# A change to a kernel

A Trainium2 kernel in raw Bass. Each change is traced through the code before it is run; then its result is given, and at the end why.

## The inputs

From the reference program:

~~~python
D_MODEL = 1024
BATCH = 1
SEQ = 256
DEPTH = 1
GLA_HEADS = 4
GLA_DK = 64
GLA_DV = 128
GLA_GATE_RANK = 16
GLA_GATE_TEMP = 16.0
GLA_CHUNK = 64
SWA_HEADS = 8
SWA_KV_HEADS = 2
SWA_HEAD_DIM = 64
SWA_WINDOW = 128
SWA_BLOCK = 128
PEER_HEADS = 8
PEER_N_KEYS = 128
PEER_N_EXPERTS = PEER_N_KEYS * PEER_N_KEYS
PEER_QUERY_DIM = 256
PEER_TOPK = 16
PEER_TOKEN_BLOCK = 128
RMS_EPS = 1e-6
GLA_QK_WIDTH = GLA_HEADS * GLA_DK
GLA_WIDTH = GLA_HEADS * GLA_DV
SWA_WIDTH = SWA_HEADS * SWA_HEAD_DIM
SWA_KV_WIDTH = SWA_KV_HEADS * SWA_HEAD_DIM
MIX_WIDTH = GLA_WIDTH + SWA_WIDTH
IN_WIDTH = 2 * GLA_QK_WIDTH + GLA_WIDTH + GLA_GATE_RANK + GLA_WIDTH + SWA_WIDTH + 2 * SWA_KV_WIDTH
DEPTH_2 = 2
N_HEADS = 8
HEAD_DIM = D_MODEL // N_HEADS
Q_LORA = 256
KV_LORA = 128
IDX_HEADS = 8
IDX_DIM = 64
IDX_TOPK_MAX = 256
N_KV_GROUPS = 2
HEADS_PER_GROUP = N_HEADS // N_KV_GROUPS
CMP_LEN = 32
CMP_STRIDE = 16
CMP_HID = 256
SLC_BLK = 64
N_SLC_MAX = 16
WIN = 512
D_FF = 4 * D_MODEL
Q_BLK = 128
def setup_inputs(seed=0):
    out = dict(first_inputs(seed))
    for name, value in second_inputs(seed + 1).items():
        if name != "x":
            out[name + "_2"] = value
    return out
def setup_inputs(seed=0):
    import zlib
    import numpy as np
    out = dict(_drawn_inputs(seed))
    spreads = {}
    factors = {'norm2_g': 3.291,
     'b_gla_alpha': 2.944,
     'gla_norm_g': 3.818,
     'swa_norm_g': 3.269,
     'g_attn_2': 2.708,
     'g_mlp_2': 15.709,
     'a_g_q_lat_2': 3.11,
     'a_g_kv_lat_2': 8.0,
     'a_g_k_idx_2': 3.164,
     'g_kv_shared_2': 200.0,
     'cmp_pos_k_2': 28.37,
     'g_final_2': 175.449,
     'cmp_pos_v_2': 64.0}
    for name, (base, spread) in spreads.items():
        noise = np.random.default_rng([zlib.crc32(name.encode()), seed]).standard_normal(out[name].shape)
        drawn = base * np.exp(spread * noise) if base else spread * noise
        out[name] = __import__('jax').numpy.asarray(drawn.astype(out[name].dtype))
    for name, factor in factors.items():
        out[name] = (out[name] * factor).astype(out[name].dtype)
    return out
~~~

## The kernel

This version passes the check below. Parts that the changes do not touch are left out, as marked.

~~~python
from contextlib import ExitStack
import concourse.bass as bass
from concourse import mybir
ALU = mybir.AluOpType
ACT = mybir.ActivationFunctionType
F32 = mybir.dt.float32
BF16 = mybir.dt.bfloat16
F32R = mybir.dt.float32r
U32 = mybir.dt.uint32
I32 = mybir.dt.int32
AX = mybir.AxisListType.X
P = 128
T = 256
TT = T // P
D = 1024
C = D // P
# ... lines 17 to 25 left out
PH, NKEY, TOPK = 8, 128, 16
NH, HD = 8, 128
IH, IDIM, ITOP = 8, 64, 64
QL = 256
NB = 32
CL, CS, NCMP = 32, 16, 15
HID = 256
# ... lines 33 to 39 stand in the diff
    SLOT[_name] = _n
    _n += _k
NSLOT = _n
MOD = 6 * C
ARING = 4
GATED_FROM = 40
GROUPS = T // 4
_USES = [("w_in", 18), ("w_out", 8), ("peer_q", 16), ("peer_u", 128), ("a_in", 4), ("q_idx", 2), ("a_o", 8),
         ("mlp0", 32), ("kv", 12), ("b_in", 8), ("b_o", 8), ("mlp1", 32)]
USE, _n = {}, 0
for _name, _k in _USES:
    USE[_name] = _n
# ... lines 52 to 66 left out
BODY = 8
_COLS = [("b_ada", 48), ("n1", 8), ("n2", 8), ("b_alpha", 2), ("gla_g", 4), ("swa_g", 4), ("fin", 8),
         ("attn", 16), ("mlp", 16), ("q_lat", 2), ("kv_lat", 1), ("k_idx", 1), ("kv_sh", 8), ("fin2", 8),
         ("pos_k", 32), ("pos_v", 32)]
COL, _n = {}, 0
for _name, _k in _COLS:
    COL[_name] = _n
    _n += _k
NCOL = _n
NORMS = ["n1", "gla", "swa", "n2", "fin", "attn0", "lat", "mlp0", "attn1", "mlp1", "fin2"]
NORM = {n: i + 1 for i, n in enumerate(NORMS)}
SQUARED = {n: i + 1 for i, n in enumerate(n for n in NORMS if n not in ("mlp0", "attn1", "mlp1"))}
def attention_units():
    units = [("swa", tt, j + 4 * half, 0, True, True) for tt in range(TT) for j in range(4) for half in range(2)]
    units += [("dsa", tt, h, 0, True, True) for tt in range(TT) for h in range(NH)]
    units += [("nsa", tt, h, b, b == 0, b == 1) for tt in range(TT) for h in range(NH) for b in range(2)]
    return units
UNITS = attention_units()
SPAN = {k: (min(i for i, u in enumerate(UNITS) if u[0] == k), 1 + max(i for i, u in enumerate(UNITS) if u[0] == k))
        for k in ("swa", "dsa", "nsa")}
OUTNO = []
for _u in UNITS:
    OUTNO.append((OUTNO[-1] if OUTNO else -1) + (1 if _u[4] else 0))
SEMS = """c_loaded x_loaded cols_loaded small_loaded xn_ready h_scaled h_chunks h2_sq h2_sum h2_scaled h2_hi h2_lo consts_made casts_made c_silu ada_used chain_dve chain_act chain_pool slots_used evacs alr_psum
alr_copied z_psum squares sums roots normed la_parts ex_ready ex_done gla_ops kl_psum kl_copied gla_scores
# ... lines 92 to 98 stand in the diff
cmp_t_copied out_ready out_stored""".split()
def build(nc, xT_d, c_d, cols_d, ada_d, weights_d, small_d, alpha_d, keys_d, relb_d, onehot_d, sinks_d, out_d):
    ctx = ExitStack()
    with ctx:
# ... lines 103 to 122 left out
        XT = sb("XT", [P, C, T])
        Xh, Xl = sb("Xh", [P, C, T], F32R), sb("Xl", [P, C, T], F32R)
        scr = sb("scr", [P, 2 * D])
        sq = sb("sq", [P, C, T])
        R = sb("R", [P, 3 * T])
        tk = sb("tk", [P, 2304])
        ones = sb("ones", [P, P])
# ... lines 130 to 132 left out
        cols = sb("cols", [P, NCOL])
        mod = sb("mod", [P, 48])
        gain = sb("gain", [P, 2 * C])
        eps = sb("eps", [P, 1])
        stats = sb("stats", [P, 16])
# ... lines 138 to 202 left out
        qT, oT = area("back", NH, T), area("back", NH, T)
        small = area("back", C, 32)
        cq, ckv, ki = area("back", 2, T), area("back", T), area("back", T)
        qi, qa = area("back", 4, T), area("back", NH, T)
        ckvT = area("back", TT, P)
# ... lines 208 to 212 left out
        HS = area("back", C, T)
# ... lines 214 to 227 left out
        HTb = area("back", C, T)
        act_h, act_l = area_r("act_h", 4, T), area_r("act_l", 4, T)
        pacc = ctx.enter_context(nc.psum_tensor("pacc", [P, C, T], F32))
        paccf = pacc[:, :, :].rearrange("p a b -> p (a b)")
        pu = ctx.enter_context(nc.psum_tensor("pu", [P, 2, 512], F32))
        pm = ctx.enter_context(nc.psum_tensor("pm", [P, 512], F32))
        pn = ctx.enter_context(nc.psum_tensor("pn", [P, 512], F32))
        iota_ps = paccf[:, 3 * 512:3 * 512 + P]
        row_dram = nc.dram_tensor("bias_row", (NH, P, BROW), F32, kind="Internal").ap()
        def slot(n):
            return ring[:, n % RING, :]
        def column(name, i=0):
            return cols[:, COL[name] + i:COL[name] + i + 1]
        def strided(view, dims):
            a = view.ap
            return bass.AP(tensor=view.tensor, offset=view.offset, ap=[list(a[0])] + [list(d) for d in dims])
# ... lines 244 to 246 left out
        def score_psum(u):
            return (pm[:, 0:T], pn[:, 0:T], pu[:, 0, 0:T], pu[:, 1, 0:T])[u % 4]
# ... lines 249 to 251 left out
        for wide in (scr, tk, early_h, early_l, kp.rearrange("p a b -> p (a b)")):
            first_rows += [wide[:, k * D:(k + 1) * D] for k in range(2)]
        first_rows += [rs.rearrange("p a b -> p (a b)"), vg.rearrange("p a b c -> p (a b c)")]
        def mod_row(n):
            return first_rows[n] if n < 2 * C else aring[:, n % ARING, :]
        def row_bank(h):
            return paccf[:, h % 2 * 512:(h % 2 + 1) * 512]
        def entry(e):
# ... lines 260 to 265 stand in the diff
            return paccf[:, (512, 1536)[u % 2]:(512, 1536)[u % 2] + T]
        def out_psum(w, rows):
            return paccf[rows, (1024, 0)[w % 2]:(1024, 0)[w % 2] + P]
        def keys_of(u):
# ... lines 270 to 272 left out
        halves = (slice(0, 512), slice(512, D))
        def split_high(act, name, k, g=None):
            n = SLOT[name] + k
            act.wait_ge(slot_full[n % RING], tick(g, BODY // RING * 16, 16 * (n // RING + 1)))
            act.wait_ge(s["slots_used"], tick(g, BODY, n - 1))
            for half in halves:
                nc.scalar.activation(ring_hi[:, n % 2, half], ring[:, n % RING, half], ACT.Copy).then_inc(s["split_hi"], 1)
# ... lines 280 to 287 left out
        def _(sp):
            for dst, src, sem in ((cols[:, :], cols_d, "cols_loaded"), (relb[0:NB, :], relb_d, "small_loaded"),
# ... lines 290 to 297 left out
            with sp.Fori(1, NSLOT // RING) as g:
                for k in range(RING):
                    sp.wait_ge(s["slots_used"], g * RING + (k + 1 - RING))
# ... lines 301 to 303 left out
            sp.dma_start(out_d, sq[:, :, :].rearrange("p a b -> p (a b)")).then_inc(s["out_stored"], 16)
            sp.wait_ge(s["out_stored"], 16)
        @block.gpsimd
        def _(pool):
            n = [0]
            def step(ins):
                n[0] += 1
                ins.then_inc(s["chain_pool"], 1)
                pool.wait_ge(s["chain_pool"], n[0])
# ... lines 313 to 340 left out
            nc.gpsimd.memset(big[:, mid_hi:NKEY, :], 1.0).then_inc(s["ones_set"], 1)
# ... lines 342 to 350 left out
            pool.wait_ge(s["slots_used"], SLOT["peer_q"])
            for i in range(2 * PH):
                split_low(pool, nc.gpsimd, "peer_q", i)
            with pool.Fori(0, NKEY // BODY) as g:
                for k in range(BODY):
                    split_low(pool, nc.gpsimd, "peer_u", k, g)
            pool.wait_ge(s["x_ready"], 2)
            pool.wait_ge(s["row_stored"], 16)
            for h in range(NH):
# ... lines 360 to 365 stand in the diff
                                         pattern=[[P, TT], [-CS, 16]], channel_multiplier=1))
            step(nc.gpsimd.affine_select(out=blk, in_=blk, compare_op=ALU.is_ge, fill=0.0, base=0,
                                         pattern=[[-16, NH]], channel_multiplier=1))
            step(nc.gpsimd.affine_select(out=blk, in_=blk, compare_op=ALU.is_ge, fill=0.0, base=15,
# ... lines 370 to 392 left out
        def _(pe):
            mm = nc.tensor.matmul
            def wait_slot(n):
                pe.wait_ge(slot_full[n % RING], 16 * (n // RING + 1))
            def project(n, e, rhs):
                wait_slot(n)
                if e >= 2:
                    pe.wait_ge(s["evacs"], e - 1)
                for c in range(C):
                    last = mm(entry(e), slot(n)[:, c * P:(c + 1) * P], rhs[:, c, :],
                              start=(c == 0), stop=(c == C - 1))
                last.then_inc(s["slots_used"], 1)
            def project_tokens(n, e, lhs):
                wait_slot(n)
                pe.wait_ge(s["evacs"], e - 1)
# ... lines 408 to 411 left out
                last.then_inc(s["slots_used"], 1)
            def norm_sum(k, chunks=C):
                pe.wait_ge(s["squares"], SQUARED[k])
                for c in range(chunks):
                    last = mm(pn[:, 0:T], ones[:, :], sq[:, c, :], start=(c == 0), stop=(c == chunks - 1))
                last.then_inc(s["sums"], 1)
# ... lines 418 to 459 left out
            def token_slot(name, k, xh, xl, g):
                n = SLOT[name] + k
                for half, w in enumerate(halves):
                    split_ready(name, k, half, g)
                    for tt in range(TT):
                        out = paccf[:, tt * D + half * 512:tt * D + (half + 1) * 512]
                        rows = slice(tt * P, (tt + 1) * P)
# ... lines 467 to 478 left out
            def attend(kind, query, keys, values, extra=None):
# ... lines 480 to 494 left out
                def products(u):
# ... lines 496 to 499 left out
                    rows, per_key = values(u)
# ... lines 501 to 542 left out
            for h in range(GH):
                for c in range(NCHUNK):
                    for i in range(NSUB):
                        rows = slice((c % 2) * 64, (c % 2) * 64 + 64)
# ... lines 547 to 558 left out
            for c in range(3):
                for h in range(GH):
                    rows = slice((c % 2) * 64, (c % 2) * 64 + 64)
# ... lines 562 to 566 left out
            for h in range(GH):
                for c in range(NCHUNK):
                    rows = slice((c % 2) * 64, (c % 2) * 64 + 64)
# ... lines 570 to 638 left out
            last.then_inc(s["lists_psum"], 1)
            with pe.Fori(GATED_FROM // BODY, (GATED_FROM + GROUPS) // BODY) as g:
                for k in range(BODY):
                    up_slot("peer_u", k, USE["peer_u"] + k, g, BODY)
                    pe.wait_ge(s["onehots"], tick(g, BODY, k - GATED_FROM + 1))
                    pe.wait_ge(s["combined"], tick(g, BODY, k - GATED_FROM + 1))
# ... lines 645 to 648 left out
                    last.then_inc(s["products"], 1)
# ... lines 650 to 652 left out
            def open_acc():
                for b in range(2 * 4):
                    last = mm(paccf[:, b * T:(b + 1) * T], zeros[:, 0:P], zeros[:, :], start=(b % 2 == 0), stop=False,
                              skip_group_check=True)
                return last
            def close_acc():
                for b in range(2 * 4):
                    last = mm(paccf[:, b * T:(b + 1) * T], zeros[:, 0:P], zeros[:, :], start=False, stop=True,
                              skip_group_check=True)
                last.then_inc(s["acc_done"], 1)
            pe.wait_ge(s["combined"], GROUPS + 2)
            pe.wait_ge(s["weighted"], GROUPS + 2)
            open_acc()
            with pe.Fori(0, NKEY // BODY) as g:
                for k in range(BODY):
                    pe.wait_ge(s["slice_lo"], g * BODY + (k + 1))
# ... lines 669 to 691 stand in the diff
                for h in range(4):
                    for r in range(2):
# ... lines 694 to 707 stand in the diff
            pe.wait_ge(s["q_copied"], 1)
            n = SLOT["uk"]
            wait_slot(n)
# ... lines 711 to 727 stand in the diff
            n = SLOT["uv"]
            wait_slot(n)
            for h in range(NH):
                last = mm(pacc[:, h, :], slot(n)[:, h * P:(h + 1) * P], oT[:, h, :], start=True, stop=True)
            last.then_inc(s["slots_used"], 1)
            for i in range(C):
                up_slot("a_o", i, USE["a_o"] + i, None, 0, "a_o" if i == 0 else None)
# ... lines 735 to 760 left out
            for kv in range(2):
                for i in range(8):
# ... lines 763 to 767 left out
                    last.then_inc(s["slots_used"], 1)
# ... lines 769 to 820 left out
        def _(act):
            n = [0]
            def step(ins):
                n[0] += 1
                ins.then_inc(s["chain_act"], 1)
                act.wait_ge(s["chain_act"], n[0])
            def f(out, in_, func, **k):
                return nc.scalar.activation(out, in_, func, **k)
            def squares(src, dst):
                f(dst, src, ACT.Square).then_inc(s["squares"], 1)
            def root(k, width=D):
                act.wait_ge(s["sums"], k)
                f(R[:, 0:T], pn[:, 0:T], ACT.Sqrt, scale=1.0 / width, bias=eps[:, 0:1]).then_inc(s["roots"], 1)
# ... lines 834 to 843 left out
            def evac(n_slot, dst, src, **k):
                act.wait_ge(s["slots_used"], n_slot + 1)
                f(dst, src, k.pop("func", ACT.Copy), **k).then_inc(s["evacs"], 1)
            def attend(kind, out_of):
# ... lines 848 to 862 left out
                def outs(u):
                    if UNITS[u][5]:
                        rows, dst = out_of(u)
# ... lines 866 to 888 left out
            for c in range(C):
                act.wait_ge(s["h_scaled"], c + 1)
                f(HTf[:, c, :], HTf[:, c, :], ACT.Identity, bias=mod[:, 2 * c + 1:2 * c + 2],
                  scale=mod[:, 2 * c:2 * c + 1]).then_inc(s["h_chunks"], 1)
# ... lines 893 to 985 left out
            def expert_tile(k, g=None):
                act.wait_ge(s["slots_used"], tick(g, BODY, SLOT["peer_u"] + k + 1))
                dst = big[:, k, :] if g is None else big[:, bass.ds(g * BODY + k, 1), :]
                f(dst, entry(USE["peer_u"] + k), ACT.Gelu).then_inc(s["evacs"], 1)
            def gated_tile(k, place, g=None):
                act.wait_ge(s["slots_used"], tick(g, BODY, SLOT["peer_u"] + k + 1))
                act.wait_ge(s["weighted"], tick(g, BODY, k - GATED_FROM + 1))
                f(place, entry(USE["peer_u"] + k), ACT.Gelu).then_inc(s["evacs"], 1)
            def value_slice(k, g=None):
                src = big[:, k, :] if g is None else big[:, bass.ds(g * BODY + k, 1), :]
                f(vh[:, k % 2, :], src, ACT.Copy).then_inc(s["slice_hi"], 1)
# ... lines 997 to 1003 left out
            f(tk[:, 1024:1280], tk[:, 1024:1280], ACT.Exp).then_inc(s["gates_exp"], 1)
            act.wait_ge(s["lists_psum"], 1)
# ... lines 1006 to 1009 left out
            last.then_inc(s["lists_copied"], 1)
# ... lines 1011 to 1014 left out
            act.wait_ge(s["combined"], GROUPS + 2)
# ... lines 1016 to 1022 left out
            act.wait_ge(s["weighted"], NKEY - GATED_FROM + 2)
            with act.Fori(0, NKEY // BODY - 1) as g:
                for k in range(BODY):
                    split_high(act, "peer_v", k + 2, g)
                    value_slice(k + 2, g)
            for k in range(NKEY - BODY, NKEY - 2):
                split_high(act, "peer_v", k + 2)
# ... lines 1030 to 1071 stand in the diff
            both_high(pacc)
            split_high(act, "a_o", 1)
            def after_product(product, name):
                for i in range(C):
                    act.wait_ge(s["evacs"], USE[product] + i + 1)
# ... lines 1077 to 1082 left out
            def mlp(name, x_no, tiles):
                root(NORM[name])
                def hidden_tile(k, g=None):
                    j, done = k % 4, (k // BODY) * 4 + k % 4
                    act.wait_ge(s["evacs"], tick(g, 4, USE[name] + done + 1))
                    f(act_t[:, j, :], relu_t[:, j, :], ACT.Square)
                    f(act_h[:, j, :], relu_t[:, j, :], ACT.Square).then_inc(s["act_hi"], 1)
# ... lines 1090 to 1110 left out
            act.wait_ge(s["slots_used"], SLOT["kv"] + 8)
            act.wait_ge(s["normed"], NORM["attn1"])
            both_high(HTb)
            for kv in range(2):
                act.wait_ge(s["slots_used"], SLOT[("w1k", "w1v")[kv]] + 8)
                f(hgelu[0:2 * NCMP, kv, :], (pm, pn)[kv][0:2 * NCMP, 0:HID], ACT.Gelu_apprx_tanh).then_inc(s["hid_gelu"], 1)
            act.wait_ge(s["hid_psum"], 1)
            f(hid.rearrange("p a b c -> p (a b) c"),
              paccf[:, 0:P].rearrange("p (a c) -> p a c", c=32)[:, :, 0:2 * NCMP], ACT.Copy).then_inc(s["hid_copied"], 1)
            act.wait_ge(s["slots_used"], SLOT["w2"] + 1)
# ... lines 1121 to 1144 left out
        def _(dve):
            v = nc.vector
            n = [0]
            def step(ins):
                n[0] += 1
                ins.then_inc(s["chain_dve"], 1)
                dve.wait_ge(s["chain_dve"], n[0])
# ... lines 1152 to 1158 left out
            def scaled(dst, src, gains, k, width=T):
                dve.wait_ge(s["roots"], k)
                step(v.reciprocal(R[:, 0:T], R[:, 0:T]))
                for c in range(len(gains)):
                    last = v.scalar_tensor_tensor(dst[:, c, :], src[:, c, :], gains[c], R[:, 0:T], ALU.mult, ALU.mult)
                return last
            def attend(kind, bias, gate=None, filler=None):
# ... lines 1166 to 1177 left out
                def normed(u):
# ... lines 1179 to 1310 left out
            v.tensor_copy(stats[:, 0:1], stats[:, 0:1]).then_inc(s["normed"], 1)
# ... lines 1312 to 1321 left out
                    v.tensor_tensor(XT[:, i, :], entry(e), XT[:, i, :], ALU.add).then_inc(s["evacs"], 1)
# ... lines 1323 to 1342 left out
                        v.tensor_tensor(XT[:, i, :], entry(e), XT[:, i, :], ALU.add).then_inc(s["evacs"], 1)
# ... lines 1344 to 1347 left out
                v.tensor_copy(stats[:, 0:1], stats[:, 0:1]).then_inc(s["x_ready"], 1)
# ... lines 1349 to 1363 left out
            v.tensor_copy(stats[:, 0:1], stats[:, 0:1]).then_inc(s["x_ready"], 1)
# ... lines 1365 to 1371 left out
            v.tensor_copy(stats[:, 0:1], stats[:, 0:1]).then_inc(s["normed"], 1)
# ... lines 1373 to 1440 left out
            def second_keys(j, g=None):
# ... lines 1442 to 1445 left out
                last.then_inc(s["onehots"], 1)
            def combine(j, g=None):
                dve.wait_ge(s["products"], tick(g, BODY, j + 1 - (GATED_FROM if g is not None else 0)))
                w = big[:, :, j * 4:j * 4 + 4] if g is None else big[:, :, bass.ds(g * 4 * BODY + (4 * j - 4 * GATED_FROM), 4)]
                dve.wait_ge(s["weighted"], tick(g, BODY, j + 2 - (GATED_FROM if g is not None else 0)))
                v.tensor_tensor(w, (pm, pn)[j % 2][:, :].rearrange("p (t e) -> p e t", t=4), w, ALU.mult)\
                    .then_inc(s["combined"], 1)
            def weigh(k, place, g=None):
                dve.wait_ge(s["evacs"], tick(g, BODY, USE["peer_u"] + k + 1))
                w = big[:, k, :] if g is None else big[:, bass.ds(g * BODY + k, 1), :].rearrange("p a b -> p (a b)")
                v.tensor_tensor(w, place, w, ALU.mult).then_inc(s["weighted"], 1)
# ... lines 1457 to 1460 left out
            v.tensor_copy(stats[:, 0:1], stats[:, 0:1]).then_inc(s["combined"], 2)
            v.tensor_copy(stats[:, 1:2], stats[:, 1:2]).then_inc(s["weighted"], 2)
            dve.wait_ge(s["ones_set"], 1)
# ... lines 1464 to 1467 left out
            with dve.Fori(GATED_FROM // BODY, (GATED_FROM + GROUPS) // BODY - 1) as g:
                for k in range(BODY):
                    combine(k, g)
                    first_keys(k + 2, g)
                    dve.wait_ge(s["combined"], tick(g, BODY, k - GATED_FROM + 3))
                    weigh(k, slab_psum(k), g)
                    second_keys(k + 2, g)
            for j in range(GROUPS - BODY, GROUPS):
# ... lines 1476 to 1478 left out
                dve.wait_ge(s["combined"], j + 3)
# ... lines 1480 to 1482 left out
            for k in range(GATED_FROM + GROUPS, NKEY):
                if k + 2 >= NKEY:
                    slice_low(k + 2 - NKEY)
                    split_low(dve, v, "peer_v", k + 2 - NKEY)
                weigh(k, slab_psum(k))
            dve.wait_ge(s["weighted"], NKEY - GATED_FROM + 2)
            with dve.Fori(0, NKEY // BODY - 1) as g:
# ... lines 1490 to 1517 stand in the diff
                L = (tt + 1) * P
                dve.wait_ge(s["rel_relu"], i + 1)
                if i % IH:
                    dve.wait_ge(s["rel_added"], i)
                    v.scalar_tensor_tensor(score[:, tt, 0:L], rel[:, i % 4, 0:L], wi[:, tt, h:h + 1], score[:, tt, 0:L],
                                           ALU.mult, ALU.add).then_inc(s["rel_added"], 1)
# ... lines 1524 to 1527 left out
            for r in range(ITOP // 8):
# ... lines 1529 to 1531 left out
                    last = v.max(top8[:, tt, :], src[:, tt, 0:L])
                step(last)
                for tt in range(TT):
                    L = (tt + 1) * P
# ... lines 1536 to 1541 stand in the diff
            step(last)
            dve.wait_ge(s["bias_ready"], 1)
            def dsa_bias(u, S, ps):
                tt, h = UNITS[u][1:3]
                L = keys_of(u)
                step(v.tensor_tensor(S, ps, Bt[:, h, T - L:T], ALU.add))
# ... lines 1548 to 1553 stand in the diff
            def mlp_out(name, k):
                inverse_root(NORM[name])
                v.tensor_copy(stats[:, 0:1], stats[:, 0:1]).then_inc(s["normed"], 1)
                def relu(k, g=None):
                    j, done = k % 4, (k // BODY) * 4 + k % 4
                    dve.wait_ge(s["slots_used"], tick(g, BODY, SLOT[name] + k + 1))
                    v.scalar_tensor_tensor(relu_t[:, j, :], entry(USE[name] + j), 0.0, R[:, 0:T], ALU.max, ALU.mult)\
                        .then_inc(s["evacs"], 1)
# ... lines 1562 to 1583 left out
            dve.wait_ge(s["acc_done"], 2)
            for c in range(C):
                v.tensor_tensor(XT[:, c, :], pacc[:, c, :], XT[:, c, :], ALU.add).then_inc(s["x_chunks"], 1)
# ... lines 1587 to 1591 left out
            def kv_out(i):
                dve.wait_ge(s["slots_used"], SLOT["kv"] + i + 1)
                if i < 8:
                    v.tensor_tensor(KV[:, KV_TILES[i], :], entry(USE["kv"] + i), R[:, 0:T], ALU.mult).then_inc(s["evacs"], 1)
                else:
                    v.tensor_copy(KV[:, KV_TILES[i], :], entry(USE["kv"] + i)).then_inc(s["evacs"], 1)
# ... lines 1598 to 1603 left out
                last = v.scalar_tensor_tensor(HTb[:, i, :], XT[:, i, :], column("attn", C + i), R[:, 0:T], ALU.mult, ALU.mult)
# ... lines 1605 to 1657 left out
            def nsa_bias(u, S, ps):
                L = keys_of(u)
                v.tensor_tensor(S, ps, Bt[:, UNITS[u][2], T - L:T], ALU.add).then_inc(s["att_biased"], 1)
# ... lines 1661 to 1667 left out
            dve.wait_ge(s["acc_done"], 3)
            v.tensor_tensor(XT[:, :, :], pacc[:, :, :], XT[:, :, :], ALU.add).then_inc(s["x_ready"], 1)
            dve.wait_ge(s["x_ready"], 4)
            scaled(sq, XT, [column("fin2", c) for c in range(C)], NORM["fin2"]).then_inc(s["out_ready"], 1)
def kernel(**inputs):
# ... lines 1673 to 1676 left out
    def tiles(w):
        return w.reshape(C, P, -1, P).transpose(2, 1, 0, 3).reshape(-1, P, D)
# ... lines 1679 to 1688 left out
    a_in = a["a_w_in_2"][0]
    kidx = a_in[:, 384:448]
    a_tiles = tiles(np.concatenate([a_in[:, :384], kidx, kidx], axis=1))
    def rows2(w):
        return w.reshape(2, P, -1, 512).transpose(2, 1, 0, 3).reshape(-1, P, D)
    def mlp(l):
        up = tiles(a["w_up_2"][l]).reshape(-1, 4, P, D)
        down = a["w_down_2"][l].reshape(-1, 4, P, D)
        return np.concatenate([up, down], axis=1).reshape(-1, P, D)
    def w1(w):
        return w.reshape(8, 4, P, HID).transpose(0, 2, 1, 3).reshape(8, P, D)
    w2 = np.concatenate([w.reshape(2, P, P).transpose(1, 0, 2).reshape(P, 256)
                         for w in (a["cmp_w2_k_2"], a["cmp_w2_v_2"])] + [np.zeros((P, 512), np.float32)], axis=1)[None]
# ... lines 1702 to 1709 stand in the diff
    small = np.concatenate([alr, a_in[:, 448:456], b_in[:, D:]], axis=1).reshape(C, P, 48).transpose(1, 0, 2)
    def cols(x):
        return x.reshape(-1, P).T
    by_chunk = [i for c in range(C) for i in (C + c, c)] + list(range(2 * C, MOD))
    k_idx_g = a["a_g_k_idx_2"][0]
    columns = np.concatenate([
        cols(a["b_ada"][0])[:, by_chunk], cols(a["norm1_g"][0]), cols(a["norm2_g"][0]), cols(a["b_gla_alpha"][0]),
# ... lines 1717 to 1740 left out
~~~

## The check

Each version is built for the chip and then run in the instruction-level simulator with its race detector on. The run must end, and the outputs must be finite and agree with the reference within bounds. A version can fail by a data race, a semaphore race, a deadlock, NaN or inf, wrong values, a read of memory that it has not written, or a refusal by the build. The simulator fills memory that was never written with NaN and refuses most reads of bytes that still belong to an earlier tile.

## Change 1, to the kernel above

~~~diff
--- before.py
+++ after.py
@@ -33,7 +33,7 @@
 FF = 4096
 BROW = 384
 _COUNTS = [("w_in", 18), ("w_out", 8), ("peer_q", 16), ("peer_u", 128),
-           ("peer_v", 128), ("a_in", 4), ("uq", 2), ("q_idx", 1), ("uk", 1), ("uv", 1), ("a_o", 8), ("mlp0", 64),
+           ("peer_v", 128), ("a_in", 4), ("q_idx", 1), ("uq", 2), ("uk", 1), ("uv", 1), ("a_o", 8), ("mlp0", 64),
            ("kv", 8), ("kv_t", 4), ("w1k", 8), ("w1v", 8), ("w2", 1), ("b_in", 8), ("b_o", 8), ("mlp1", 64)]
 SLOT, _n = {}, 0
 for _name, _k in _COUNTS:
@@ -92,7 +92,7 @@
 gla_scores_masked state_psum states_ready intra_psum inter_psum intra_copied gla_o_ready gla_done att_scored
 att_biased att_max att_exp att_normed att_transposed att_copied att_pv att_out peer_scored peer_copied
 peer_read split_hi split_lo split_lo_pool x_hi x_split raw_hi raw_lo raw_sq sum_ready x_chunks slice_hi slice_lo act_hi gate_logits gates_exp lists_ready
-lists_psum lists_copied ones_set onehots products combined weighted acc_copied turned acc_done x_ready widx_psum
+lists_psum lists_copied ones_set onehots products combined weighted acc_copied turned acc_done x_ready fin_x fin_sq fin_in hs_in latents lat_sq lat_scaled q_in ckv_in widx_psum
 widx_copied rel_psum rel_relu rel_added causal_done relb_spread row_psum row_copied row_stored bias_loaded
 bias_ready q_copied qabs_copied ckv_psum ckv_copied act_tiles hs_ready windows_ready hid_gelu hid_psum
 hid_copied hid_spread kc_copied vc_ready gate_psum gate_exp cmp_psum cmp_shifted cmp_exp cmp_ready cmp_t
@@ -260,6 +260,12 @@
             return pu[:, e % 2, 0:T]
         def slab_psum(k):
             return (paccf[:, 0:T], paccf[:, 1024:1024 + T])[k % 2] if k < GATED_FROM + GROUPS else (pm, pn)[k % 2][:, 0:T]
+        fin_w = tk[:, 0:D].rearrange("p (a b) -> p a b", b=P)
+        fin_col = tk[:, D:D + 2 * C]
+        r_own, r_both, r_both2 = R[:, 0:T], R[:, T:2 * T], R[:, 2 * T:3 * T]
+        lat = tk[:, D + T:D + 4 * T]
+        def latent(i):
+            return paccf[:, i * 512:i * 512 + T]
         def turned_acc(c):
             return (pu[:, 0, :], pu[:, 1, :], pm[:, :], pn[:, :])[c // 2][:, c % 2 * T:(c % 2 + 1) * T]
         def turned_psum(u):
@@ -360,6 +366,14 @@
                 src = bass.AP(tensor=row_dram.tensor, offset=h * P * BROW + P - 1, ap=[[BROW - 1, P], [1, T]])
                 pool.dma_start(Bt[:, h, :], src).then_inc(s["bias_loaded"], 16)
             pool.dma_start(small, small_d[:, :, 16:48]).then_inc(s["bias_loaded"], 16)
+            pool.wait_ge(s["normed"], NORM["fin"])
+            pool.wait_ge(s["fin_in"], C)
+            pool.wait_ge(s["fin_sq"], C)
+            for c in range(C):
+                step(nc.gpsimd.tensor_tensor(XT[:, c, :], XT[:, c, :], r_own, ALU.mult))
+            for c in range(C):
+                last = nc.gpsimd.tensor_scalar(XT[:, c, :], XT[:, c, :], column("fin", c), None, ALU.mult)
+            last.then_inc(s["x_ready"], 1)
             step(nc.gpsimd.memset(cmask, 1.0))
             step(nc.gpsimd.memset(blk, 1.0))
             step(nc.gpsimd.affine_select(out=cmask, in_=cmask, compare_op=ALU.is_ge, fill=0.0, base=1 - CL,
@@ -669,23 +683,56 @@
                     token_slot("peer_v", k, vh[:, k % 2, :], vl[:, k % 2, :], g)
             close_acc()
             turn_back(1)
-            norm_sum("fin")
-            norm_sum("attn0")
-            pe.wait_ge(s["normed"], NORM["attn0"])
-            for i in range(4):
-                project(SLOT["a_in"] + i, USE["a_in"] + i, HTb)
+            def latent_slot(i, ready):
+                n = SLOT["a_in"] + i
+                wait_slot(n)
+                for c in range(C):
+                    if ready:
+                        pe.wait_ge(s["fin_in"], c + 1)
+                    last = mm(latent(i), slot(n)[:, c * P:(c + 1) * P], HTb[:, c, :], start=(c == 0), stop=(c == C - 1))
+                last.then_inc(s["slots_used"], 1)
+            latent_slot(0, True)
+            pe.wait_ge(s["fin_x"], 4)
+            for c in range(C):
+                pe.wait_ge(s["fin_sq"], c + 1)
+                mm(pu[:, 0, 0:T], ones[:, :], sq[:, c, :], start=(c == 0), stop=(c == C - 1), skip_group_check=True)
+                last = mm(pu[:, 1, 0:T], fin_w[:, c, :], sq[:, c, :], start=(c == 0), stop=(c == C - 1), skip_group_check=True)
+            last.then_inc(s["sums"], 2)
+            for i in range(1, 4):
+                latent_slot(i, False)
+            pe.wait_ge(s["fin_x"], C)
+            pe.wait_ge(s["lat_sq"], 2)
+            mm(pn[:, 0:T], ones[:, :], sq[:, 0, :], start=True, stop=False)
+            mm(pn[:, 0:T], ones[:, :], sq[:, 1, :], start=False, stop=True)
+            pe.wait_ge(s["lat_sq"], 4)
+            mm(pm[:, :], ones[:, :], sq[:, 2:4, :], start=True, stop=True).then_inc(s["sums"], 1)
+            n, e = SLOT["q_idx"], USE["q_idx"]
+            wait_slot(n)
+            pe.wait_ge(s["roots"], NORM["attn0"])
+            pe.wait_ge(s["evacs"], USE["a_in"] + 2)
+            for j in range(4):
+                for r in range(2):
+                    last = mm(pu[:, (e + j // 2) % 2, j % 2 * T:(j % 2 + 1) * T], slot(n)[:, r * 512 + j * P:r * 512 + (j + 1) * P], cq[:, r, :],
+                              start=(r == 0), stop=(r == 1))
+            last.then_inc(s["slots_used"], 1)
             pe.wait_ge(s["bias_loaded"], 16 * (NH + 1))
+            pe.wait_ge(s["hs_in"], 1)
+            pe.wait_ge(s["lat_scaled"], 1)
             for tt in range(TT):
                 for c in range(C):
-                    last = mm(pm[:, tt * 8:tt * 8 + 8], HTb[:, c, tt * P:(tt + 1) * P], small[:, c, 0:8],
+                    last = mm(pm[:, tt * 8:tt * 8 + 8], HS[:, c, tt * P:(tt + 1) * P], small[:, c, 0:8],
                               start=(c == 0), stop=(c == C - 1))
             last.then_inc(s["widx_psum"], 1)
-            pe.wait_ge(s["squares"], SQUARED["lat"])
+            pe.wait_ge(s["evacs"], e + 2)
             pe.wait_ge(s["widx_copied"], 1)
-            mm(pn[:, 0:T], ones[:, :], sq[:, 0, :], start=True, stop=False)
-            mm(pn[:, 0:T], ones[:, :], sq[:, 1, :], start=False, stop=True)
-            mm(pm[:, :], ones[:, :], sq[:, 2:4, :], start=True, stop=True).then_inc(s["sums"], 1)
-            pe.wait_ge(s["normed"], NORM["lat"])
+            for i in range(TT * IH):
+                tt, h = i // IH, i % IH
+                rows = slice((h % 2) * 64, (h % 2) * 64 + 64)
+                if i >= 4:
+                    pe.wait_ge(s["rel_relu"], i - 3)
+                mm(score_psum(i)[:, 0:(tt + 1) * P], qi[rows, h // 2, tt * P:(tt + 1) * P], ki[rows, 0:(tt + 1) * P],
+                   start=True, stop=True).then_inc(s["rel_psum"], 1)
+            pe.wait_ge(s["q_in"], 1)
             for i in range(2):
                 n = SLOT["uq"] + i
                 wait_slot(n)
@@ -694,14 +741,8 @@
                         last = mm(pacc[:, 4 * i + h, :], slot(n)[:, r * 512 + h * P:r * 512 + (h + 1) * P], cq[:, r, :],
                                   start=(r == 0), stop=(r == 1))
                 last.then_inc(s["slots_used"], 1)
-            n, e = SLOT["q_idx"], USE["q_idx"]
-            wait_slot(n)
-            pe.wait_ge(s["evacs"], e)
-            for j in range(4):
-                for r in range(2):
-                    last = mm(pu[:, (e + j // 2) % 2, j % 2 * T:(j % 2 + 1) * T], slot(n)[:, r * 512 + j * P:r * 512 + (j + 1) * P], cq[:, r, :],
-                              start=(r == 0), stop=(r == 1))
-            last.then_inc(s["slots_used"], 1)
+            pe.wait_ge(s["rel_relu"], TT * IH)
+            pe.wait_ge(s["ckv_in"], 1)
             for tt in range(TT):
                 last = nc.tensor.transpose(pn[:, tt * P:(tt + 1) * P], ckv[:, tt * P:(tt + 1) * P], ident[:, :])
             last.then_inc(s["ckv_psum"], 1)
@@ -711,17 +752,8 @@
             for h in range(NH):
                 last = mm(pacc[:, h, :], slot(n)[:, h * P:(h + 1) * P], qT[:, h, :], start=True, stop=True)
             last.then_inc(s["slots_used"], 1)
-            pe.wait_ge(s["evacs"], e + 2)
             pe.wait_ge(s["ckv_copied"], 1)
-            for i in range(TT * IH):
-                tt, h = i // IH, i % IH
-                rows = slice((h % 2) * 64, (h % 2) * 64 + 64)
-                if i >= 4:
-                    pe.wait_ge(s["rel_relu"], i - 3)
-                mm(score_psum(i)[:, 0:(tt + 1) * P], qi[rows, h // 2, tt * P:(tt + 1) * P], ki[rows, 0:(tt + 1) * P],
-                   start=True, stop=True).then_inc(s["rel_psum"], 1)
             pe.wait_ge(s["qabs_copied"], 1)
-            pe.wait_ge(s["rel_relu"], TT * IH)
             attend("dsa", lambda u: qa[:, UNITS[u][2], UNITS[u][1] * P:(UNITS[u][1] + 1) * P],
                    lambda u: ckv[:, 0:keys_of(u)], lambda u: (slice(0, P), [ckvT[:, k, :] for k in range(TT)]))
             pe.wait_ge(s["att_out"], OUTNO[SPAN["dsa"][1] - 1] + 1)
@@ -1030,42 +1062,38 @@
                 value_slice(k + 2)
             act.wait_ge(s["acc_done"], 1)
             f(scr[:, 0:D], paccf[:, 0:D], ACT.Copy).then_inc(s["acc_copied"], 1)
-            act.wait_ge(s["x_ready"], 2)
-            squares(XT[:, :, :], sq[:, :, :])
-            root(NORM["fin"])
-            act.wait_ge(s["x_ready"], 3)
-            squares(XT[:, :, :], sq[:, :, :])
-            root(NORM["attn0"])
+            for c in range(C):
+                act.wait_ge(s["fin_x"], c + 1)
+                f(sq[:, c, :], XT[:, c, :], ACT.Square).then_inc(s["fin_sq"], 1)
+            act.wait_ge(s["sums"], NORM["attn0"])
+            f(r_own, pu[:, 0, 0:T], ACT.Sqrt, scale=1.0 / D, bias=eps[:, 0:1]).then_inc(s["roots"], 1)
+            def latent_square(i):
+                act.wait_ge(s["slots_used"], SLOT["a_in"] + i + 1)
+                f(sq[:, i, :], latent(i), ACT.Square).then_inc(s["lat_sq"], 1)
+            act.wait_ge(s["normed"], NORM["fin"])
+            f(r_both, r_both, ACT.Sqrt, scale=1.0 / D, bias=eps[:, 0:1]).then_inc(s["roots"], 1)
             for i in range(4):
-                evac(SLOT["a_in"] + i, (cq[:, 0, :], cq[:, 1, :], ckv, ki)[i], entry(USE["a_in"] + i))
-            act.wait_ge(s["evacs"], USE["a_in"] + 4)
-            f(sq[:, 0:2, :], cq, ACT.Square)
-            f(sq[:, 2, :], ckv, ACT.Square)
-            squares(ki, sq[:, 3, :])
+                latent_square(i)
+            act.wait_ge(s["lat_scaled"], 1)
+            f(lat[:, T:3 * T], lat[:, T:3 * T], ACT.Sqrt, scale=1.0 / P, bias=eps[:, 0:1])
+            f(lat[:, 0:T], lat[:, 0:T], ACT.Sqrt, scale=1.0 / QL, bias=eps[:, 0:1]).then_inc(s["roots"], 1)
             act.wait_ge(s["widx_psum"], 1)
             f(wi, pm[:, 0:TT * IH].rearrange("p (a b) -> p a b", a=TT), ACT.Copy,
               scale=float(IH) ** -0.5 * float(IDIM) ** -0.5).then_inc(s["widx_copied"], 1)
-            act.wait_ge(s["sums"], NORM["lat"])
-            f(R[:, 0:T], pn[:, 0:T], ACT.Sqrt, scale=1.0 / QL, bias=eps[:, 0:1])
-            f(R[:, T:3 * T], pm[:, :], ACT.Sqrt, scale=1.0 / P, bias=eps[:, 0:1]).then_inc(s["roots"], 1)
-            for i in range(2):
-                act.wait_ge(s["slots_used"], SLOT["uq"] + i + 1)
-                last = f(qT[:, 4 * i:4 * i + 4, :], pacc[:, 4 * i:4 * i + 4, :], ACT.Copy)
-            last.then_inc(s["q_copied"], 1)
-            act.wait_ge(s["slots_used"], SLOT["q_idx"] + 1)
-            for j in range(2):
-                f(qi[:, 2 * j:2 * j + 2, :], pu[:, (USE["q_idx"] + j) % 2, :].rearrange("p (a b) -> p a b", a=2), ACT.Copy)\
-                    .then_inc(s["evacs"], 1)
-            act.wait_ge(s["ckv_psum"], 1)
-            f(ckvT, pn[:, 0:T].rearrange("p (a b) -> p a b", a=TT), ACT.Copy).then_inc(s["ckv_copied"], 1)
-            act.wait_ge(s["slots_used"], SLOT["uk"] + 1)
-            f(qa, pacc[:, :, :], ACT.Copy, scale=float(HD) ** -0.5).then_inc(s["qabs_copied"], 1)
             for i in range(TT * IH):
                 tt = i // IH
                 act.wait_ge(s["rel_psum"], i + 1)
                 if i >= 4:
                     act.wait_ge(s["rel_added"], i - 3)
                 f(rel[:, i % 4, 0:(tt + 1) * P], score_psum(i)[:, 0:(tt + 1) * P], ACT.Relu).then_inc(s["rel_relu"], 1)
+            for i in range(2):
+                act.wait_ge(s["slots_used"], SLOT["uq"] + i + 1)
+                last = f(qT[:, 4 * i:4 * i + 4, :], pacc[:, 4 * i:4 * i + 4, :], ACT.Copy)
+            last.then_inc(s["q_copied"], 1)
+            act.wait_ge(s["ckv_psum"], 1)
+            f(ckvT, pn[:, 0:T].rearrange("p (a b) -> p a b", a=TT), ACT.Copy).then_inc(s["ckv_copied"], 1)
+            act.wait_ge(s["slots_used"], SLOT["uk"] + 1)
+            f(qa, pacc[:, :, :], ACT.Copy, scale=float(HD) ** -0.5).then_inc(s["qabs_copied"], 1)
             split_high(act, "a_o", 0)
             attend("dsa", lambda u: (slice(0, P), oT[:, UNITS[u][2], UNITS[u][1] * P:(UNITS[u][1] + 1) * P]))
             act.wait_ge(s["slots_used"], SLOT["uv"] + 1)
@@ -1490,28 +1518,64 @@
                 for k in range(BODY):
                     split_low(dve, v, "peer_v", k + 2, g)
                     slice_low(k + 2, g)
+            step(v.tensor_tensor(fin_col[:, 0:C], cols[:, COL["fin"]:COL["fin"] + C], cols[:, COL["attn"]:COL["attn"] + C], ALU.mult))
+            step(v.tensor_tensor(fin_col[:, C:2 * C], cols[:, COL["fin"]:COL["fin"] + C], cols[:, COL["fin"]:COL["fin"] + C], ALU.mult))
+            def squared_weights(c):
+                v.tensor_scalar(fin_w[:, c, :], ones[:, :], fin_col[:, C + c:C + c + 1], None, ALU.mult)
             for k in range(NKEY - BODY, NKEY - 2):
                 split_low(dve, v, "peer_v", k + 2)
                 slice_low(k + 2)
+                squared_weights(k - (NKEY - BODY))
+            squared_weights(C - 2)
+            squared_weights(C - 1)
             dve.wait_ge(s["acc_done"], 1)
             v.tensor_copy(scr[:, D:2 * D], paccf[:, D:2 * D]).then_inc(s["acc_copied"], 1)
-            for i in range(C):
-                dve.wait_ge(s["turned"], i // 2 + 1)
-                last = v.scalar_tensor_tensor(XT[:, i, :], turned_acc(i), mod[:, 40 + i:41 + i], XT[:, i, :],
-                                              ALU.mult, ALU.add)
-            last.then_inc(s["x_ready"], 1)
-            dve.wait_ge(s["x_ready"], 2)
-            scaled(XT, XT, [column("fin", c) for c in range(C)], NORM["fin"]).then_inc(s["x_ready"], 1)
-            dve.wait_ge(s["x_ready"], 3)
-            v.tensor_copy(stats[:, 0:1], stats[:, 0:1]).then_inc(s["normed"], 1)
-            scaled(HTb, XT, [column("attn", c) for c in range(C)], NORM["attn0"]).then_inc(s["normed"], 1)
+            def attn_in(c):
+                dve.wait_ge(s["fin_x"], c + 1)
+                v.tensor_scalar(HTb[:, c, :], XT[:, c, :], fin_col[:, c:c + 1], None, ALU.mult).then_inc(s["fin_in"], 1)
+            for c in range(C):
+                dve.wait_ge(s["turned"], c // 2 + 1)
+                v.scalar_tensor_tensor(XT[:, c, :], turned_acc(c), mod[:, 40 + c:41 + c], XT[:, c, :],
+                                       ALU.mult, ALU.add).then_inc(s["fin_x"], 1)
+                if c:
+                    attn_in(c - 1)
+            attn_in(C - 1)
+            v.tensor_copy(stats[:, 0:1], stats[:, 0:1]).then_inc(s["x_ready"], 1)
+            dve.wait_ge(s["roots"], NORM["fin"])
+            step(v.reciprocal(r_own, r_own))
+            step(v.tensor_tensor(r_both2, r_own, r_own, ALU.mult))
+            v.tensor_tensor(r_both, pu[:, 1, 0:T], r_both2, ALU.mult).then_inc(s["normed"], 1)
+            dve.wait_ge(s["roots"], NORM["attn0"])
+            step(v.reciprocal(r_both, r_both))
+            step(v.tensor_tensor(r_both, r_both, r_own, ALU.mult))
+            v.tensor_tensor(r_both2, r_both, r_both, ALU.mult)
+            for i in range(2):
+                dve.wait_ge(s["lat_sq"], i + 1)
+                v.scalar_tensor_tensor(cq[:, i, :], latent(i), column("q_lat", i), r_both, ALU.mult, ALU.mult)\
+                    .then_inc(s["evacs"], 1)
+            dve.wait_ge(s["fin_in"], C)
+            for c in range(C):
+                last = v.tensor_tensor(HS[:, c, :], HTb[:, c, :], r_both, ALU.mult)
+            last.then_inc(s["hs_in"], 1)
+            dve.wait_ge(s["lat_sq"], 4)
+            v.scalar_tensor_tensor(ki, latent(3), column("k_idx"), r_both, ALU.mult, ALU.mult).then_inc(s["evacs"], 1)
+            v.scalar_tensor_tensor(ckv, latent(2), column("kv_lat"), r_both, ALU.mult, ALU.mult).then_inc(s["evacs"], 1)
+            dve.wait_ge(s["sums"], NORM["lat"])
+            v.tensor_tensor(lat[:, T:3 * T].rearrange("p (a b) -> p a b", a=2), pm[:, :].rearrange("p (a b) -> p a b", a=2),
+                            strided(r_both2[:, 0:1], [[0, 2], [1, T]]), ALU.mult)
+            step(v.tensor_tensor(lat[:, 0:T], pn[:, 0:T], r_both2, ALU.mult))
+            v.tensor_copy(stats[:, 0:1], stats[:, 0:1]).then_inc(s["lat_scaled"], 1)
             dve.wait_ge(s["roots"], NORM["lat"])
-            step(v.reciprocal(R[:, 0:3 * T], R[:, 0:3 * T]))
-            for i in range(2):
-                v.scalar_tensor_tensor(cq[:, i, :], cq[:, i, :], column("q_lat", i), R[:, 0:T], ALU.mult, ALU.mult)
-            v.scalar_tensor_tensor(ckv, ckv, column("kv_lat"), R[:, T:2 * T], ALU.mult, ALU.mult)
-            v.scalar_tensor_tensor(ki, ki, column("k_idx"), R[:, 2 * T:3 * T], ALU.mult, ALU.mult)\
-                .then_inc(s["normed"], 1)
+            step(v.reciprocal(lat[:, 2 * T:3 * T], lat[:, 2 * T:3 * T]))
+            v.tensor_tensor(ki, ki, lat[:, 2 * T:3 * T], ALU.mult)
+            step(v.reciprocal(lat[:, 0:T], lat[:, 0:T]))
+            dve.wait_ge(s["slots_used"], SLOT["q_idx"] + 1)
+            for j in range(2):
+                v.tensor_tensor(qi[:, 2 * j:2 * j + 2, :], pu[:, (USE["q_idx"] + j) % 2, :].rearrange("p (a b) -> p a b", a=2),
+                                strided(lat[:, 0:1], [[0, 2], [1, T]]), ALU.mult).then_inc(s["evacs"], 1)
+            v.tensor_tensor(cq, cq, strided(lat[:, 0:1], [[0, 2], [1, T]]), ALU.mult).then_inc(s["q_in"], 1)
+            step(v.reciprocal(lat[:, T:2 * T], lat[:, T:2 * T]))
+            v.tensor_tensor(ckv, ckv, lat[:, T:2 * T], ALU.mult).then_inc(s["ckv_in"], 1)
             dve.wait_ge(s["widx_copied"], 1)
             for i in range(TT * IH):
                 tt, h = i // IH, i % IH
@@ -1536,6 +1600,7 @@
                     src = score if r == 0 else work
                     last = v.match_replace(work[:, tt, 0:L], top8[:, tt, :], src[:, tt, 0:L], -3.0e38)
                 step(last)
+            dve.wait_ge(s["x_ready"], 2)
             for tt in range(TT):
                 L = (tt + 1) * P
                 last = v.tensor_scalar(selb[:, tt, 0:L], work[:, tt, 0:L], -2.0e38, NEG, ALU.is_gt, ALU.mult)
@@ -1548,6 +1613,8 @@
                 v.tensor_tensor(S, S, selb[:, tt, 0:L], ALU.add).then_inc(s["att_biased"], 1)
             split_low(dve, v, "a_o", 0)
             attend("dsa", dsa_bias)
+            dve.wait_ge(s["x_ready"], 3)
+            v.tensor_copy(stats[:, 0:1], stats[:, 0:1]).then_inc(s["normed"], 2)
             both_low("a_o", pacc)
             split_low(dve, v, "a_o", 1)
             raw_residual("a_o", "mlp0")
@@ -1702,8 +1769,8 @@
     b_in = a["b_w_in_2"][0]
     weights = np.concatenate([
         tiles(np.concatenate([qg, kg, rg, qs, ks, vg, vs], axis=1)), tiles(w_out),
-        tiles(a["w_peer_q"][0]), u, v, a_tiles, rows2(a["a_w_uq_2"][0].reshape(QL, -1)),
-        rows2(a["a_w_q_idx_2"][0].reshape(QL, -1)), a["a_w_uk_2"][0].transpose(2, 1, 0).reshape(1, P, D),
+        tiles(a["w_peer_q"][0]), u, v, a_tiles, rows2(a["a_w_q_idx_2"][0].reshape(QL, -1)),
+        rows2(a["a_w_uq_2"][0].reshape(QL, -1)), a["a_w_uk_2"][0].transpose(2, 1, 0).reshape(1, P, D),
         a["a_w_uv_2"][0].reshape(1, P, D), tiles(a["a_w_o_2"][0]), mlp(0), tiles(a["w_kv_shared_2"])[list(KV_TILES)],
         w1(a["cmp_w1_k_2"]), w1(a["cmp_w1_v_2"]), w2, tiles(b_in[:, :D]), tiles(a["b_w_o_2"][0]), mlp(1)])
     assert weights.shape == (NSLOT, P, D)
~~~

### Trace

1. Hunks in the diff's order.
- `_COUNTS`: `q_idx` moves ahead of `uq`. `SEMS` gains `fin_x fin_sq fin_in hs_in latents lat_sq lat_scaled q_in ckv_in`.
- Views: `fin_w` = tk 0..1023, `fin_col` = tk 1024..1039, `lat` = tk 1280..2047, `r_own/r_both/r_both2` = the thirds of `R`, `latent(i)` = PSUM bank i of `paccf`.
- Pool: scales `XT` in place, then `x_ready` +1.
- PE: `norm_sum("fin")`, `norm_sum("attn0")` and the `squares` wait for `lat` go. `latent_slot`, two sum groups in `pu`, `sums` +2 and earlier q_idx and rel products arrive.
- ACT: two `squares(XT...)`, `squares(ki...)` and two `root` calls go. `fin_sq`, `lat_sq` and three root steps arrive.
- DVE: fin residual by chunk, `attn_in`, delayed scaling, `qi` evacuation, `x_ready` waits, `normed` +2.
- Host: weight rows reordered.

2. Weight order. `_COUNTS` now gives a_in 4, q_idx 1, uq 2, uk 1. The host concatenates `a_tiles`, `rows2(a_w_q_idx_2)`, `rows2(a_w_uq_2)`, uk. PE consumes a_in 0..3, q_idx, uq 0..1, uk. All three orders agree. `_USES` has no uq entry and keeps a_in then q_idx.

3. `normed`. By `NORM`, n2=4, fin=5, attn0=6, lat=7, mlp0=8. DVE adds one at the `r_both` product (5) and two after the dsa attention (7), so mlp0 still arrives at 8. ACT and Pool wait for 5, which comes from DVE alone.

4. `sums` and `roots`. The last `pu` product adds 2, giving 6, and the pm product gives 7. ACT waits for 6, then makes `r_own` (roots 5). DVE waits for 5, forms `r_both`, and `normed` reaches 5. ACT takes its root (roots 6), which DVE awaits. `lat` gives roots 7. No cycle appears here.

5. `x_ready`. DVE makes it 2 after `attn_in(C - 1)`. Pool makes it 3, behind `normed` 5, which DVE issues later than its own increment. The final DVE add makes 4, after DVE has waited for 3. Two engines increment, but in a forced order.

6. `squares`. Is every removed increment matched by a smaller threshold? `SQUARED` numbers the names outside mlp0, attn1 and mlp1: n1 1, gla 2, swa 3, n2 4, fin 5, attn0 6, lat 7, fin2 8. No hunk touches that line. Before the change ACT adds one each at fin, attn0 and `squares(ki, sq[:, 3, :])`, so fin2's addition is the eighth. After it, ACT uses `fin_sq` and `lat_sq`, and no added line increments `squares`. The count stands at 4 after n2 and reaches only 5 with the fin2 square. `norm_sum(k)` still runs `pe.wait_ge(s["squares"], SQUARED[k])`, which is 8 for fin2.

7. Does the fin2 sum use that helper? The PE lines 769 to 820 and the ACT lines 1121 to 1144 are left out. The printed end of DVE is `scaled(sq, XT, ..., NORM["fin2"])`, which waits for roots 11. `root(k)` waits for sums 11. The XT it normalises is made by one whole-tensor add with `x_ready`, the shape that the removed `squares(XT...)` code served, and `SQUARED` contains fin2. With that helper PE stops at 5 < 8, sums stays at 10, roots at 10, `out_ready` never comes and SP waits for ever. The hunk offsets run on without a gap (+65 before the last DVE insertion, +67 at the host hunk), so no unseen hunk changes the net number of lines, and no printed hunk repairs the count.

8. PSUM reuse. `latent(0)` writes bank 0 after `turn_back(1)`, whose input `scr` came from `acc_copied`; its inner waits are not printed. The `pu` sums follow `fin_x` 4, and chunks 0..3 are exactly the two `pu` banks. pn and pm follow `fin_x` 8. q_idx writes `pu` after roots 6: ACT read bank 0 before roots 5, and DVE read bank 1 before `normed` 5, which ACT awaited. These close.

9. Same-bank readers of the latents: ACT squares `latent(i)`, then DVE reads it behind `lat_sq` i+1, and bank 3 then bank 2 behind `lat_sq` 4. uq overwrites banks 0 and 1 after `q_in`, later than those DVE reads on a strict FIFO queue. The uk product covers bank 2 and 3 after `q_copied`, also later.

10. `evacs`. DVE adds two for cq, two for ki and ckv, two for qi: six, matching a_in 4 plus q_idx 2. PE waits for USE a_in + 2 before reading cq, and for e + 2 before rel. Between those, PE's wait for `lat_scaled` needs sums 7, issued before q_idx. DVE's wait for SLOT q_idx + 1 needs only the two cq evacuations. No cycle.

11. Pool's `XT` writes follow `fin_in` 8 and `fin_sq` 8, so both readers are finished. Each chunk's first product has a `step`. All operands are SBUF, legal for Pool. DVE next touches `XT` after `x_ready` 3.

12. DVE read-after-write. `attn_in` waits on `fin_x`, HS on `fin_in`, and ki sits behind a later `step`. `r_both2` is written without a `step` and read in the `lat` products twelve instructions later; `sums` 7 depends on PE and ACT work that does not follow that write. The Trainium skill's page "VectorE: DVE Perf Modes" says a same-engine read-after-write is not made safe by the DRAIN, yet measured that one intervening op removed the stale read. Twelve stand between, so this is a possible race report and not a certain one.

13. HS and the tk views alias areas whose allocation is partly unprinted. Nothing printed shows a live owner.

14. Weighing. The strongest fault is the `squares` count, 5 against a threshold of 8 on every schedule, provided the left-out tail calls `norm_sum("fin2")`, as the printed table and the DVE tail imply. The `r_both2` read would be met earlier but is only possible. The forecast is that the run reaches the final norm and hangs there.

Verdict before the run: it deadlocks (chance of passing: 12 in 100).

### Result

The version failed with a data race.

~~~text
RaceCondition: Single-core race (core 0)
READ(R_58) without proper synchronization with prior op WRITE(R_58) which is DVE instruction #1455, but this READ is only synchronized with DVE instructions through #1454.
Prior Instruction I-9542 : DVE TensorTensor wait:S[chain_dve]>=127 out=[dt.float32@R_58_set+512:[[768, 128], [1, 256]]] in=[dt.float32@R_58_set+256:[[768, 128], [1, 256]], dt.float32@R_58_set+256:[[768, 128], [1, 256]]] op=AluOpType.mult 
Current Instruction I-9560 : DVE TensorTensor wait:S[sums]>=7 out=[dt.float32@tk_59_set+1536:[[2304, 128], [1, 512]]] in=[dt.float32@pm_set:[[512, 128], [1, 512]], dt.float32@R_58_set+512:[[768, 128], [0, 2], [1, 256]]] op=AluOpType.mult 
~~~

## Trying a fix

Step 12: DVE #1455, I-9542, writes `r_both2` (R_58+512) after `chain_dve` 127 covers only #1454; I-9560 reads it at `sums` 7. It needs `step`. No second unstepped read shows. Steps 6 and 7 likely leave a hang, so `SQUARED` drops three names.

~~~diff
--- before.py
+++ after.py
@@ -76,5 +76,5 @@
 NORMS = ["n1", "gla", "swa", "n2", "fin", "attn0", "lat", "mlp0", "attn1", "mlp1", "fin2"]
 NORM = {n: i + 1 for i, n in enumerate(NORMS)}
-SQUARED = {n: i + 1 for i, n in enumerate(n for n in NORMS if n not in ("mlp0", "attn1", "mlp1"))}
+SQUARED = {n: i + 1 for i, n in enumerate(n for n in NORMS if n not in ("fin", "attn0", "lat", "mlp0", "attn1", "mlp1"))}
 def attention_units():
     units = [("swa", tt, j + 4 * half, 0, True, True) for tt in range(TT) for j in range(4) for half in range(2)]
@@ -1549,5 +1549,5 @@
             step(v.reciprocal(r_both, r_both))
             step(v.tensor_tensor(r_both, r_both, r_own, ALU.mult))
-            v.tensor_tensor(r_both2, r_both, r_both, ALU.mult)
+            step(v.tensor_tensor(r_both2, r_both, r_both, ALU.mult))
             for i in range(2):
                 dve.wait_ge(s["lat_sq"], i + 1)
~~~

The step makes DVE wait for its own `r_both2` write before any `lat` product, and it waits on no other engine. `SQUARED["fin2"]` falls from 8 to 5, the count that n1, gla, swa, n2 and fin2 supply; the printed uses of the three dropped names are gone. What remains is risk in left-out lines, such as a clash of the `tk` views or `HS` with their other owners. Chance of passing: 80 in 100.

The patched version passed the check.

The pass confirms that the two hunks together suffice in the simulator; the patched version was not run on a chip. The `step` supplies the missing order and cures the fault. The `SQUARED` hunk guesses at the left-out fin2 lines. No run tested either hunk alone, so neither the hang nor its cure is proven. No further place shows.

## Why change 1 failed

The rule behind the message is that a DVE read needs a wait or an explicit drain that covers the completion of the DVE write; queue order is neither. Before the change the reciprocal over all of `R` stood in a `step`, so its thirds were complete before DVE read them.

The second rule is that a threshold may not exceed the count that all the increments together can reach. Removing three `squares` increments leaves 5 in all. A fin2 sum made by the left-out lines through `norm_sum`, which is likely, would wait for 8.

On a chip the stale value is unlikely. The Trainium skill's VectorE page says the DRAIN does not make such a read safe, but in its measured cases one intervening DVE op removed the stale read. Twelve stand here: two `cq`, eight `HS`, `ki` and `ckv`. This exact pair was not run on a chip, so the objection is likely the checker's alone.

The trace in hindsight. Step 12 found the exact pair and then called it "a possible race report and not a certain one", because twelve instructions lay between. That applied a chip measurement to a checker that orders accesses by waits. The printed code had the answer: no `step` on the `r_both2` line, and no wait before the read on anything DVE signals at or after it. The report was therefore certain and came before the final norm. Step 14 ranked it below the hang.

The hang of steps 6 and 7 is likely a real second fault, but no run showed it: the race stopped the first version, and the patched version changed `SQUARED` together with the `step`.

Step 9 is incomplete in saying that uq overwrites banks 0 and 1. `pacc[:, 4 * i + h, :]` with i = 1 covers chunks 4 to 7, banks 2 and 3. Its conclusion survives, since both uq passes follow `q_in`.

To carry over. When a change adds DVE instructions, check for each same-engine read that some wait or explicit drain before it covers the completion of the write. For this checker, other instructions standing between do not replace that wait or drain.
